# A change to a kernel

A Trainium2 kernel in raw Bass. Each change is traced through the code before it is run; then its result is given, and at the end why.

## The inputs

From the reference program:

~~~python
D_MODEL = 1024
BATCH = 1
SEQ = 256
DEPTH = 2
GRID_W = 64
CTX_LEN = 256
N_EVEN = (DEPTH + 1) // 2
N_ODD = DEPTH // 2
N_MOD = 6
FNET_GROUPS = 4
FNET_GROUP_DIM = 128
FNET_WIDTH = FNET_GROUPS * FNET_GROUP_DIM
NA_HEADS = 8
NA_HEAD_DIM = 64
NA_WIDTH = NA_HEADS * NA_HEAD_DIM
NA_KH_MAX = 8
NA_KW = 16
EVEN_IN_WIDTH = FNET_WIDTH + 3 * NA_WIDTH
EVEN_MIX_WIDTH = FNET_WIDTH + NA_WIDTH
GQA_Q_HEADS = 12
GQA_KV_HEADS = 3
GQA_HEAD_DIM = 64
GQA_Q_WIDTH = GQA_Q_HEADS * GQA_HEAD_DIM
GQA_KV_WIDTH = GQA_KV_HEADS * GQA_HEAD_DIM
Q_BLOCK = 128
ROPE_THETA = 10000.0
S5_GROUPS = 16
S5_GROUP_DIM = 16
S5_WIDTH = S5_GROUPS * S5_GROUP_DIM
S5_STATE = 64
S5_DT_MIN = 0.001
S5_DT_MAX = 0.1
ODD_IN_WIDTH = GQA_Q_WIDTH + 2 * GQA_KV_WIDTH + S5_WIDTH
ODD_MIX_WIDTH = GQA_Q_WIDTH + S5_WIDTH
D_FF_DENSE = 2816
N_EXPERTS = 8
TOP_K = 2
D_FF_EXPERT = 3584
EPS = 1e-6
NEG_INF = -1e30
kernel_name = 'hybrid_fourier_natten_gqa_s5_moe_dit'
~~~

The reference program's inputs, by name, type and shape:

~~~text
x: float32 [1, 256, 1024]
c: float32 [1, 1024]
ctx: float32 [1, 256, 1024]
c_ctx: float32 [1024]
ev_mod_w: float32 [1, 1024, 6144]
ev_mod_b: float32 [1, 6144]
ev_norm_mix: float32 [1, 1024]
ev_norm_ffn: float32 [1, 1024]
ev_w_in: float32 [1, 1024, 2048]
ev_q_gain: float32 [1, 64]
ev_k_gain: float32 [1, 64]
ev_rpb: float32 [1, 8, 15, 31]
ev_w_out: float32 [1, 1024, 1024]
ev_ffn_w1: float32 [1, 1024, 2816]
ev_ffn_w3: float32 [1, 1024, 2816]
ev_ffn_w2: float32 [1, 2816, 1024]
od_mod_w: float32 [1, 1024, 6144]
od_mod_b: float32 [1, 6144]
od_norm_mix: float32 [1, 1024]
od_norm_ffn: float32 [1, 1024]
od_w_in: float32 [1, 1024, 1408]
od_q_gain: float32 [1, 64]
od_k_gain: float32 [1, 64]
od_s5_a_re: float32 [1, 2, 16, 64]
od_s5_a_im: float32 [1, 2, 16, 64]
od_s5_log_step: float32 [1, 2, 16]
od_s5_b_re: float32 [1, 2, 16, 64, 16]
od_s5_b_im: float32 [1, 2, 16, 64, 16]
od_s5_c_re: float32 [1, 2, 16, 16, 64]
od_s5_c_im: float32 [1, 2, 16, 16, 64]
od_s5_d: float32 [1, 256]
od_s5_glu_w: float32 [1, 256, 256]
od_s5_glu_b: float32 [1, 256]
od_w_out: float32 [1, 1024, 1024]
od_router_w: float32 [1, 1024, 8]
od_router_b: float32 [1, 8]
od_exp_w1: float32 [1, 8, 1024, 3584]
od_exp_w3: float32 [1, 8, 1024, 3584]
od_exp_w2: float32 [1, 8, 3584, 1024]
~~~

## The kernel

This version passes the check below. Parts that the changes do not touch are left out, as marked.

~~~python
from contextlib import ExitStack
import numpy as np
import concourse.bass as bass
from concourse import mybir
F32 = mybir.dt.float32
F32R = mybir.dt.float32r
I32 = mybir.dt.int32
ALU = mybir.AluOpType
ACT = mybir.ActivationFunctionType
AX = mybir.AxisListType.X
P = 128
D = 1024
DC = D // P
SEQ = CTX = 256
GRID_W = 64
LAT_TILES, TILES = SEQ // P, (SEQ + CTX) // P
TOK = SEQ + CTX
# ... lines 18 to 30 left out
RING, HALVES, HALF = 3, 6, 2048
FG = [6, 6, 6, 4]
IN_COLS = [(1152, 256), (0, 512), (512, 256), (768, 384)]
UP_SLOTS, DOWN_SLOTS = FC // 2, 2 * len(FG)
# ... lines 35 to 40 left out
S_OUT_E, S_FFN = 28, 30
S_IN_O = S_FFN + UP_SLOTS + DOWN_SLOTS
# ... lines 43 to 49 left out
F_UNITS = 2 * (UP_SLOTS + DOWN_SLOTS)
PASSES = ((0, 0), (0, 1), (1, 0))
RES_FFN = 8 * len(FG)
# ... lines 53 to 96 left out
def build(nc, a, out):
    ctx = ExitStack()
    with ctx:
# ... lines 100 to 103 left out
        bank = [ctx.enter_context(nc.psum_tensor(f"bank{i}", [P, 512], F32)) for i in range(8)]
# ... lines 105 to 112 left out
        X = sb("X", [P, TILES, D])
# ... lines 114 to 119 left out
        with ExitStack() as dense:
# ... lines 121 to 125 left out
            hTr = ffn("hTr", [P, 2, DC, TOK], F32R)
            gTr = ffn("gTr", [P, 2, max(FG), TOK], F32R)
# ... lines 128 to 142 left out
        ss = sb("ss", [P, TILES])
        rstd = sb("rstd", [P, TILES])
# ... lines 145 to 155 left out
        xn = B[:, 0:TILES * D].rearrange("p (t d) -> p t d", t=TILES)
        hn = B[:, 0:4 * TOK * 4].rearrange("p (n t c) -> p n t c", n=4, t=TILES)
# ... lines 158 to 172 left out
        kn = B[:, 1536:3072].rearrange("p (t h b d) -> p t h b d", t=TILES, h=KVH, b=2)
        vn = B[:, 3072:3840].rearrange("p (t c) -> p t c", t=TILES)
        un = B[:, 3840:4864].rearrange("p (t c) -> p t c", t=TILES)
# ... lines 176 to 224 left out
        split_hi, split_lo, unit_done = sem("split_hi"), sem("split_lo"), sem("unit_done")
# ... lines 226 to 244 left out
        ffn_tail = sem("ffn_tail")
        up_silu, g_full, g_hi, g_lo = sem("up_silu"), sem("g_full"), sem("g_hi"), sem("g_lo")
        ht_hi, ht_lo = sem("ht_hi"), sem("ht_lo")
# ... lines 248 to 274 left out
        def part(i, h, n=HALF):
            return (WR if i == 0 else rest)[:, h % HALVES, 0:n]
# ... lines 277 to 282 left out
        for q, ks in enumerate(FG):
            for n in range(sum(FG[:q]) // 2, sum(FG[:q + 1]) // 2):
                F_SLOTS.append(("up", n))
                F_ORDER += [("up", n, m) for m in range(2)]
            for d in range(2):
                F_SLOTS.append(("down", q, d))
                F_ORDER += [("down", q, d, kh) for kh in range(2)]
        def read(i):
# ... lines 291 to 293 left out
            if i < S_FFN:
                return res_psum, 7 + i - S_OUT_E
            if i < S_IN_O:
                return unit_done, 2 * (i - S_FFN + 1)
# ... lines 298 to 300 left out
        IN_JOBS = [(n, t) for n in range(4) for t in range(LAT_TILES if n in (1, 2) else TILES)]
        ATTN_E = 2 * NA_HEADS
        def unit_width(g):
            what = F_ORDER[g]
            return HALF if what[0] == "up" else FG[what[1]] // 2 * 512
# ... lines 306 to 332 left out
        def _(sp):
# ... lines 334 to 339 left out
            for i, (what, n) in enumerate(EARLY):
# ... lines 341 to 343 left out
            for j, what in enumerate(F_SLOTS):
                if what[0] == "up":
                    load(S_FFN + j, a["ffn_up"][what[1]])
                else:
                    load(S_FFN + j, a["ffn_down"][2 * what[1] + what[2]], FG[what[1]] // 2 * 512)
            for n in range(3):
                load(S_IN_O + n, a["od_in"][n], IN_COLS[n][1] * DC // 2)
            sp.wait_ge(unit_done, F_UNITS)
# ... lines 352 to 374 left out
            def expert_half(e, n, u, wait):
                h = (2 * S_MOE + u) % HALVES
                if wait:
                    sp.wait_ge(unit_done, F_UNITS + E_UNITS * n + u - HALVES + 1)
                    sp.sem_inc(halves_reused, 1)
# ... lines 380 to 403 left out
        def _(pe):
# ... lines 405 to 465 left out
            def qk_turn_even():
                for j in range(8):
# ... lines 468 to 472 left out
                    for t in range(TILES):
# ... lines 474 to 497 left out
                        mm.then_inc(four_b, 1)
            def attention(steps, j0):
                n = len(steps)
                for r in range(n + 2):
                    if r < n:
                        q, k, keys = steps[r][0:3]
                        i = 2 * (j0 + r)
                        if i >= 2:
                            pe.wait_ge(exp_done, i - 1)
                        for h in range(2):
                            pe.matmul(bank[(i + h) % 3][:, 0:keys], q[h], k[h], start=True, stop=True).then_inc(scores[h], 1)
                        if steps is EVEN_STEPS:
                            if r == 0:
                                pe.wait_ge(four_o, 8)
                            modulation(LATE + r, (0, 1))
                    if r >= 2:
                        pe_pv(steps[r - 2], j0 + r - 2)
                    if 1 <= r <= n:
                        for h in range(2):
                            i = 2 * (j0 + r - 1) + h
                            pe.wait_ge(prob_ready, i + 1)
                            if i >= 2:
                                pe.wait_ge(pt_ready, i - 1)
                            for c in range(steps[r - 1][2] // P):
                                mm = pe.transpose(bank[3 + i % 2][:, c * P:(c + 1) * P],
                                                  prob[:, i % 3, c * P:(c + 1) * P], ident)
                            mm.then_inc(prob_turned, 1)
                        if steps is EVEN_STEPS:
                            modulation_turn(LATE + r - 1)
                    if steps is ODD_STEPS:
                        s5_step(r)
            def pe_pv(step, k):
                keys, v = step[2:4]
                pe.wait_ge(pt_ready, 2 * k + 2)
                if k >= 1:
                    pe.wait_ge(o_ready, k)
                o = bank[5][:, P * (k % 2):P * (k % 2) + P]
                for c in range(keys // P):
                    for h in range(2):
                        mm = pe.matmul(o[HALVES2[h], :], v[h][c], pT[:, k % 2, h, c * P:(c + 1) * P],
                                       start=(c == 0), stop=(c == keys // P - 1))
                        if c == keys // P - 1:
                            mm.then_inc(o_psum, 1)
            def gate_row(q, x):
                layer, m, streams = GATES[q]
                s, half = divmod(x, 2)
                k = 2 * sum(GATES[i][2] for i in range(q)) + x
                if k >= 1:
                    pe.wait_ge(gate_ready, k)
                else:
                    pe.wait_ge(four_o, 8)
                for j in range(4):
                    c = m + 4 * half + j
                    mm = pe.matmul(bank[7][:, j * P:(j + 1) * P], mod[layer][:, c, s:s + 1].to_broadcast([P, P]), ident,
                                   start=True, stop=True)
                mm.then_inc(gate_psum, 1)
            def w_out(slot0, tiles, oTv, r0, gate):
                for b in range(2 * tiles):
                    t, half = divmod(b, 2)
                    if t == 0:
                        wait_slot(pe, slot0 + half)
                    w = slot(slot0 + half).rearrange("p (k n) -> p k n", k=DC)
                    if slot0 == S_OUT_E and b == 3:
                        pe.wait_ge(mod_ready, 1)
                    if b >= 4:
                        pe.wait_ge(res_gated, r0 + b - 3)
                    for c in range(DC):
                        mm = pe.matmul(bank[3 + b % 4][:, :], oTv[:, c, t * P:(t + 1) * P],
                                       w[:, c, :], start=(c == 0), stop=(c == DC - 1))
                    mm.then_inc(res_psum, 1)
                    if b < tiles:
                        gate_row(gate, b)
            def dense_swiglu(r0):
                for u, what in enumerate(F_ORDER):
                    pe.wait_ge(split_lo, u + 1)
                    if what[0] == "up":
                        n, m = what[1:]
                        w = [part(i, 2 * S_FFN + u).rearrange("p (k n) -> p k n", k=DC) for i in range(2)]
                        if n:
                            pe.wait_ge(up_silu if m == 0 else g_full, 2 * n)
# ... lines 578 to 587 stand in the diff
                                                   stop=(c == DC - 1 and x == 2))
                    else:
                        q, d, kh = what[1:]
                        k0, ks = sum(FG[:q]), FG[q] // 2
                        w = [part(i, 2 * S_FFN + u, ks * 512).rearrange("p (k n) -> p k n", k=ks) for i in range(2)]
                        if kh == 0:
                            if d == 0 and q:
                                pe.wait_ge(res_gated, r0 + 8 * q - 4)
                            if d == 0 and q == 0:
# ... lines 597 to 612 stand in the diff
                            for t in range(TILES):
                                for x, (i, j) in enumerate(PASSES):
                                    mm = pe.matmul(bank[t + (4 if d == 0 else 0)][:, :],
                                                   gTr[:, i, c, t * P:(t + 1) * P], w[j][:, k, :],
                                                   start=(c == 0 and x == 0), stop=(c == FG[q] - 1 and x == 2))
                    mm.then_inc(unit_done, 1)
                    if u < 4:
                        gate_row(1, u)
            pe.wait_ge(cond_ready, 1)
            pe.wait_ge(cst_landed, 16)
            for s in range(4):
                modulation(s, (0, 1))
                if s:
                    modulation_turn(s - 1)
            modulation_turn(3)
            norm_turn(0)
            w_in_even()
            qk_turn_even()
            fourier()
            pe.wait_ge(qk_act, 4)
            pe.wait_ge(qk_dve, 4)
            attention(EVEN_STEPS, 0)
            pe.wait_ge(o_ready, len(EVEN_STEPS))
            pe.wait_ge(four_o, 8)
            w_out(S_OUT_E, 4, oT, 0, 0)
            norm_turn(1)
            dense_swiglu(8)
            def w_in_odd():
                wait_ht(2)
                for i, (n, t) in enumerate(IN_JOBS):
                    if t == 0:
                        wait_slot(pe, S_IN_O + n)
                    if i >= 4:
                        pe.wait_ge(*((in_copied, i + 5) if i < 8 else (in_normed, i + 1)))
                    w_ = IN_COLS[n][1]
                    h = 2 * ((S_IN_O + n) % RING)
                    w = ring[:, h:h + 2, 0:DC // 2 * w_].rearrange("p h (k n) -> p h k n", n=w_)
                    for c in range(DC):
                        mm = pe.matmul(bank[4 + i % 4][:, 0:w_], hT[:, c, t * P:(t + 1) * P], w[:, c // 4, c % 4, :],
                                       start=(c == 0), stop=(c == DC - 1))
                    mm.then_inc(in_psum, 1)
            def turn_odd():
                for jj in range(6):
                    j = 8 + jj
                    if jj == 0:
                        pe.wait_ge(head_ready, 12)
                    if jj == 3:
                        pe.wait_ge(head_ready, 16)
                    pe.wait_ge(qk_act if j % 2 == 0 else qk_dve, j // 2)
                    for t in range(4):
                        o = bank[j % 2][:, t * P:(t + 1) * P]
                        if jj < 3:
                            mm = pe.transpose(o, qn[:, t % 2, (2 * jj + t // 2) * P:(2 * jj + t // 2 + 1) * P], ident)
                        else:
                            mm = pe.transpose(o, kn[:, t, jj - 3, :, :].rearrange("p b d -> p (b d)"), ident)
                    mm.then_inc(qk_turned, 1)
            def s5_tables():
                pe.wait_ge(wet_landed, 16)
                for k in range(8):
                    if k == 2:
                        pe.wait_ge(in_normed, 16)
                    if k >= 3:
                        pe.wait_ge(we_dve if k % 2 else we_act, (k - 3) // 2 + 1)
                    for x in range(4):
                        mm = pe.transpose(bank[2 + k % 3][:, x * P:(x + 1) * P], w_et(2 * k + x // 2, x % 2), ident)
                    mm.then_inc(we_turned, 1)
                for g in range(S5_GROUPS):
                    if g % 8 == 0:
                        pe.wait_ge(u_act if g == 0 else u_dve, 1)
                    mm = pe.transpose(bank[6 + g // 8][:, 64 * (g % 8):64 * (g % 8) + 64], U2[:, g, :], ident[0:64, 0:64])
                    if g % 8 == 7:
                        mm.then_inc(u_turned, 1)
                pe.wait_ge(pad_ready, 1)
                pe.wait_ge(wo_landed, 16)
                for j in range(PAIRS):
                    o = bank[5][32 * (j % 4):32 * (j % 4) + 32, 240 * (j // 4):240 * (j // 4) + 240]
                    f, r = j, PAIRS + j
                    every = slice(0, P)
                    pe.matmul(o[:, 0:128], pad[:, 0, r, :], w_o(r, 0, 1, every), start=True, stop=False)
                    pe.matmul(o[:, 0:128], pad[:, 1, r, :], w_o(r, 1, 1, every), start=False, stop=False)
                    pe.matmul(o[:, 112:128], pad[:, 0, f, :], w_o(f, 0, 0, every)[:, 0:16], start=False, stop=False)
                    pe.matmul(o[:, 128:240], pad[:, 0, f, :], w_o(f, 0, 0, every)[:, 16:128], start=False, stop=False)
                    mm = pe.matmul(o[:, 112:240], pad[:, 1, f, :], w_o(f, 1, 0, every), start=False, stop=True)
                mm.then_inc(lag_psum, 1)
            def s5_local(d, js):
                if js[0] == 0:
                    if d == 0:
                        pe.wait_ge(we_act, 4)
                        pe.wait_ge(we_dve, 4)
                        pe.wait_ge(ut_act, 2)
                        pe.wait_ge(ut_dve, 2)
                    else:
                        pe.wait_ge(s5_e_used, 1)
                for j in js:
                    for i in range(2):
                        for c in range(2):
                            mm = pe.matmul(bank[6 + c][64 * i:64 * i + 64, 64 * j:64 * j + 64],
                                           W_E[:, PAIRS * d + j, c, 64 * i:64 * i + 64], UT[d][:, 2 * j + i, :],
                                           start=True, stop=True)
                if js[-1] == PAIRS - 1:
                    mm.then_inc(s5_e, 1)
            def s5_out(q):
                if q == 0:
                    pe.wait_ge(t_landed, 16 * CHUNK)
                    pe.wait_ge(s5_prev, 2)
                half = slice(64 * (q % 2), 64 * (q % 2) + 64)
                for x in range(5):
                    for j in range(4):
                        g = 4 * j + q
                        o = bank[6 + q % 2][32 * j:32 * j + 32, 128 * (q // 2):128 * (q // 2) + 128]
# ... lines 723 to 781 left out
            for o, parts in ((0, [(tri, 0)]), (8, [(one, 0), (tri, 1)]), (16, [(one, 0), (one, 1)])):
                for k, (m, t) in enumerate(parts):
# ... lines 784 to 802 left out
            def expert(e, rnd):
                n = e + NE * rnd
                g = F_UNITS + E_UNITS * n
                pe.wait_ge(xe_lo, n + 1 + rnd)
                for u in range(E_UNITS):
                    pe.wait_ge(split_lo, g + u + 1)
                    w = [part(i, 2 * S_MOE + u) for i in range(2)]
                    if u < 2 * W13_SLOTS:
                        m, kh = divmod(u, 2)
                        if kh == 0:
                            pe.wait_ge(e_gated, W13_SLOTS * n + m + 1)
                        for k in range(4):
                            for x, (i, j) in enumerate(PASSES):
                                mm = pe.matmul(bank[m % 2][:, :], xer[:, i, 4 * kh + k, :],
                                               w[j][:, 512 * k:512 * k + 512],
                                               start=(kh == 0 and k == 0 and x == 0),
                                               stop=(kh == 1 and k == 3 and x == 2))
                        mm.then_inc(unit_done, 1)
                        if kh == 1 and m >= 1:
                            turn_hidden(n, m - 1)
                    else:
                        v = u - 2 * W13_SLOTS
                        pe.wait_ge(heT_lo, 2 + W13_SLOTS * n + v + 1)
                        for k in range(2):
                            c = 2 * v + k
                            for h in range(2):
                                for x, (i, j) in enumerate(PASSES):
# ... lines 830 to 832 left out
                        mm.then_inc(unit_done, 1)
# ... lines 834 to 882 left out
        def _(act):
# ... lines 884 to 899 left out
            def squares(q):
# ... lines 901 to 903 left out
                for t in range(tiles):
                    if q:
                        act.wait_ge(res_done, before - (tiles - 1 - t if q == 2 else 2 * (tiles - 1 - t)))
                    if q == 1 and t == TILES - 1:
# ... lines 908 to 914 left out
            def modulate(q):
                layer, sh, sc = NORMS[q][0:3]
                act.wait_ge(coef_ready, q + 1)
                for c in range(0, DC, 2):
                    act.wait_ge(xn_turned, DC * q + c + 1)
                    if q == 1 and c >= 4:
                        act.wait_ge(ht_lo, c - 3)
# ... lines 922 to 927 left out
                    for cc in (c, c + 1) if q == 1 else ():
                        act.wait_ge(ht_act if cc == c else ht_dve, (DC + cc) // 2 + 1)
                        act.activation(hTr[:, 0, cc, :], hf[:, cc % 4, :], ACT.Copy).then_inc(ht_hi, 1)
# ... lines 931 to 1006 left out
            def split(g, h):
                act.wait_ge(half_landed[h % HALVES], 16 * (h // HALVES + 1))
                if g >= HALVES:
                    act.wait_ge(unit_done, g - HALVES + 1)
                n = unit_width(g)
                act.activation(part(0, h, n), ring[:, h % HALVES, 0:n], ACT.Copy).then_inc(split_hi, 1)
            act.wait_ge(mod_turned, 24)
            for g in range(2):
                split(g, 2 * S_FFN + g)
            squares(1)
            modulate(1)
            for g in range(2, AHEAD):
                split(g, 2 * S_FFN + g)
            for u, what in enumerate(F_ORDER):
                if u + AHEAD < F_UNITS:
                    split(u + AHEAD, 2 * S_FFN + u + AHEAD)
                if what[0] == "down":
                    continue
                n, m = what[1:]
                if m == 0:
                    act.wait_ge(unit_done, u + 1)
# ... lines 1028 to 1031 left out
                else:
                    for f in range(2):
                        act.wait_ge(g_full, 2 * n + f + 1)
                        act.activation(gTr[:, 0, (2 * n + f) % max(FG), :], gf[:, f, :], ACT.Copy).then_inc(g_hi, 1)
# ... lines 1036 to 1040 left out
            for i, (n, t) in enumerate(IN_JOBS):
                act.wait_ge(in_psum, 16 + i + 1)
                ps = bank[4 + i % 4]
                if n == 0:
                    act.activation(un[:, t, :], ps[:, 0:256], ACT.Copy).then_inc(in_copied, 1)
                    continue
# ... lines 1047 to 1071 left out
            def split_unit(n, u):
                h = 2 * S_MOE + u
                act.wait_ge(half_landed[h % HALVES], 16 * (h // HALVES + 1) + n * (16 * E_UNITS // HALVES))
                act.wait_ge(unit_done, F_UNITS + E_UNITS * n + u - HALVES + 1)
                act.activation(part(0, h), ring[:, h % HALVES, :], ACT.Copy).then_inc(split_hi, 1)
# ... lines 1077 to 1090 left out
            def tasks(n, u, rnd):
                g = F_UNITS + E_UNITS * n
                if u < 2 * W13_SLOTS and u % 2 == 1:
                    m = u // 2
                    act.wait_ge(unit_done, g + u + 1)
# ... lines 1096 to 1102 left out
                if u == E_UNITS - 1:
                    act.wait_ge(unit_done, g + E_UNITS)
# ... lines 1105 to 1150 left out
        def _(dve):
# ... lines 1152 to 1170 left out
            def modulated(layer, lo, hi, norms):
# ... lines 1172 to 1187 left out
                if layer:
                    dve.sem_inc(mod_ready, 1)
# ... lines 1190 to 1196 left out
            def normed_tile(q, t):
                dve.wait_ge(square_sum, sum(NORMS[i][3] for i in range(q)) + t + 1)
                rsqrt_mean(rstd[:, t:t + 1], ss[:, t:t + 1], D)
                dve.tensor_scalar(XN(q, t), X[:, t, :], rstd[:, t:t + 1], None, ALU.mult).then_inc(xn_ready, 1)
            def modulate(q):
                layer, sh = NORMS[q][0:2]
                for c in range(1, DC, 2):
                    dve.wait_ge(xn_turned, DC * q + c + 1)
                    if q == 1 and c >= 4:
                        dve.wait_ge(ht_lo, c - 3)
# ... lines 1207 to 1212 left out
                    for cc in (c - 1, c) if q == 1 else ():
                        dve.wait_ge(ht_hi, cc + 1)
                        dve.tensor_tensor(hTr[:, 1, cc, :], hf[:, cc % 4, :], hTr[:, 0, cc, :].bitcast(F32),
                                          ALU.subtract).then_inc(ht_lo, 1)
            def gated_sum(half_tiles, r0, banks, buf, gate, wait):
                for k, (half, t) in enumerate(half_tiles):
# ... lines 1219 to 1262 left out
                dve.wait_ge(four_b, u + 1)
                if u == 0:
                    dve.wait_ge(qk_turned, 8)
                dve.tensor_copy(oT[:, g, s * SEQ:(s + 1) * SEQ], bank[6 + u % 2][:, 0:SEQ]).then_inc(four_o, 1)
            def attention(steps, j0, oTv, c0):
                n = len(steps)
                for r in range(n + 2):
                    if r < n:
                        keys, _, p, s, t = steps[r][2:7]
                        for h in range(2):
                            i = 2 * (j0 + r) + h
                            sc = bank[i % 3]
                            dve.wait_ge(scores[h], j0 + r + 1)
                            if steps is EVEN_STEPS and s == 0:
                                dve.wait_ge(bias_ready, 2 * p + h + 1)
                                dve.tensor_tensor(sc[:, 0:SEQ], sc[:, 0:SEQ], bias[(2 * p + h) % 4][:, t * SEQ:(t + 1) * SEQ],
                                                  ALU.add).then_inc(bias_used, 1)
                                dve.wait_ge(bias_used, i + 1)
                            if i >= 4:
                                dve.wait_ge(exp_done, i - 3)
                            dve.tensor_reduce(nmax[:, i % 4:i % 4 + 1], sc[:, 0:keys], AX, ALU.max,
                                              negate=True).then_inc(row_max, 1)
                        for h in range(2):
                            i = 2 * (j0 + r) + h
                            dve.wait_ge(exp_done, i + 1)
                            step(dve.reciprocal(rinv[:, i % 4:i % 4 + 1], rsum[:, i % 4:i % 4 + 1]))
                            dve.tensor_scalar(prob[:, i % 3, 0:keys], prob[:, i % 3, 0:keys], rinv[:, i % 4:i % 4 + 1],
                                              None, ALU.mult).then_inc(prob_ready, 1)
                        if steps is EVEN_STEPS:
                            modulation_row(LATE + r)
                    if r >= 2:
                        k = j0 + r - 2
                        p, s, t = steps[r - 2][4:7]
                        dve.wait_ge(o_psum, 2 * k + 2)
                        dve.tensor_copy(oTv[:, c0 + p, s * SEQ + t * P:s * SEQ + (t + 1) * P],
                                        bank[5][:, P * (k % 2):P * (k % 2) + P]).then_inc(o_ready, 1)
                    if steps is ODD_STEPS:
                        for x in (2 * r, 2 * r + 1):
                            s5_step(x)
            attention(EVEN_STEPS, 0, oT, 4)
            halves4 = [(half, t) for t in range(4) for half in range(2)]
            modulated(0, 32, 48, (1,))
            modulated(1, 0, 48, (2, 3))
            def split(g):
                h, n = 2 * S_FFN + g, unit_width(g)
                dve.wait_ge(split_hi, g + 1)
                dve.tensor_tensor(part(1, h, n), ring[:, h % HALVES, 0:n], part(0, h, n).bitcast(F32),
                                  ALU.subtract).then_inc(split_lo, 1)
            gated_sum(halves4[:2], 0, [3, 4], tmp, G, 0)
            split(0)
            gated_sum(halves4[2:4], 2, [5, 6], tmp, G, 0)
            normed_tile(1, 0)
            split(1)
            gated_sum(halves4[4:6], 4, [3, 4], tmp, G, 0)
            normed_tile(1, 1)
            gated_sum(halves4[6:], 6, [5, 6], tmp, G, 0)
            normed_tile(1, 2)
            normed_tile(1, 3)
            modulate(1)
            for g in range(2, AHEAD):
                split(g)
            for u, what in enumerate(F_ORDER):
                if u + AHEAD < F_UNITS:
                    split(u + AHEAD)
                if what[0] == "up" and what[2] == 1:
                    n = what[1]
                    dve.wait_ge(unit_done, u + 1)
                    dve.wait_ge(up_silu, 2 * n + 2)
                    if n:
                        dve.wait_ge(g_lo, 2 * n)
                    for f in range(2):
                        dve.tensor_tensor(gf[:, f, :], sil[:, f, :], bank[2 + f][:, :], ALU.mult).then_inc(g_full, 1)
                    for f in range(2):
                        c = (2 * n + f) % max(FG)
                        dve.wait_ge(g_hi, 2 * n + f + 1)
                        dve.tensor_tensor(gTr[:, 1, c, :], gf[:, f, :], gTr[:, 0, c, :].bitcast(F32),
                                          ALU.subtract).then_inc(g_lo, 1)
                if what[0] == "down" and what[3] == 1 and u < F_UNITS - 1:
                    q, d = what[1:3]
                    dve.wait_ge(unit_done, u + 1)
                    gated_sum([(d, t) for t in range(4)], 8 + 8 * q + 4 * d, [4, 5, 6, 7] if d == 0 else [0, 1, 2, 3],
                              tmpf, GF, 8)
# ... lines 1345 to 1352 stand in the diff
                heads = (0, 8, 4, 3)[n]
                w_ = heads * HD
                dve.wait_ge(in_squared, 8 + i + 1)
                dve.tensor_reduce(hss[:, 0:heads], sqo[:, i % 2, 0:w_].rearrange("p (h d) -> p h d", d=HD), AX,
                                  ALU.add).then_inc(in_summed, 1)
                dve.wait_ge(in_summed, 8 + i + 1)
                rsqrt_mean(hss[:, 0:heads], hss[:, 0:heads], HD)
                dst = (kn[:, t, :, 0, :] if n == 3 else
                       qn[:, t, 512 * (n - 1):512 * (n - 1) + w_].rearrange("p (h d) -> p h d", d=HD))
                dve.tensor_tensor(dst, bank[4 + i % 4][:, 0:w_].rearrange("p (h d) -> p h d", d=HD),
                                  hss[:, 0:heads].unsqueeze(2).to_broadcast([P, heads, HD]),
                                  ALU.mult).then_inc(in_normed, 1)
                dve.wait_ge(in_normed, 8 + i + 1)
            for k in range(0, 8, 2):
                dve.wait_ge(we_turned, k + 1)
                dve.tensor_copy(W_E[:, 2 * k:2 * k + 2, :, :].rearrange("p u c s -> p (u c s)"),
                                bank[2 + k % 3][:, :]).then_inc(we_dve, 1)
            dve.wait_ge(u_landed, 16)
            dve.tensor_copy(U2[:, 8:16, :].rearrange("p g (b n) -> p b g n", b=CHUNK),
                            U[:, :, 128:256].rearrange("p b (g n) -> p b g n", g=8)).then_inc(u_dve, 1)
            dve.wait_ge(pad_ready, 1)
            for h in range(2):
                dve.wait_ge(ut_act, h + 1)
                dve.tensor_copy(UT[1][:, 8 * h:8 * h + 8, :].rearrange("p g (s a) -> p (g s) a", s=2)[:, :, ::-1],
                                UT[0][:, 8 * h:8 * h + 8, :].rearrange("p g (s a) -> p (g s) a", s=2)).then_inc(ut_dve, 1)
            dve.wait_ge(lag_psum, 1)
            step(dve.tensor_copy(lag.rearrange("p h m -> p (h m)"), bank[5][:, 0:480]))
            for h in range(2):
                zero_lag = lag[:, h, 112:128]
                ins = dve.scalar_tensor_tensor(out=zero_lag, in0=cst[:, C_E16:C_E16 + 16],
                                               scalar=vec[:, V_D + h:V_D + h + 1], in1=zero_lag,
                                               op0=ALU.mult, op1=ALU.add)
            step(ins)
            dve.sem_inc(lag_ready, 1)
            for j in range(9, 14, 2):
                dve.wait_ge(qk_turned, j + 1)
                jj = j - 8
                dve.tensor_copy(HT[:, 512 * jj:512 * jj + 512], bank[1][:, :]).then_inc(qk_dve, 1)
            def s5_step(r):
                d, x = divmod(r, 6)
                if d < 2:
                    of = slice(PAIRS * d, PAIRS * d + PAIRS)
                    er, ei = [bank[6 + c][:, :].rearrange("p (u a) -> p u a", u=PAIRS) for c in range(2)]
                    co, si = rot[0][:, of, :], rot[1][:, of, :]
                    t0, t1 = [v.rearrange("p (u a) -> p u a", u=PAIRS) for v in vt]
                    back = slice(31, 63)
                    b = [v.rearrange("p (u a) -> p u a", u=PAIRS) for v in bt]
                    if x == 0:
                        if d == 0:
                            dve.wait_ge(rot_landed, 16)
                        dve.wait_ge(s5_e, d + 1)
                        dve.tensor_tensor(zz[0][:, of, :], er, co, ALU.mult)
                        dve.tensor_tensor(t0, ei, si, ALU.mult)
                        dve.tensor_tensor(zz[1][:, of, :], ei, co, ALU.mult)
                        step(dve.tensor_tensor(t1, er, si, ALU.mult))
                        dve.sem_inc(s5_e_used, 1)
                    if x == 1:
                        dve.tensor_tensor(zz[0][:, of, :], zz[0][:, of, :], t0, ALU.add)
                        step(dve.tensor_tensor(zz[1][:, of, :], zz[1][:, of, :], t1, ALU.subtract))
                    if 1 <= x < 4:
                        for y in ((0, 1, 2), (3, 4, 5), (6, 7))[x - 1]:
                            u = PAIRS * d + y
                            r8 = s5v[:, S_R, u:u + 1].to_broadcast([P, 64])
                            for c in range(2):
                                ins = dve.tensor_tensor_scan(zz[c][:, u, :], r8, zz[c][:, u, :], 0.0, ALU.mult, ALU.add)
                        step(ins)
                    if x == 4:
                        zr, zi, co, si = (v[:, :, back] for v in (zz[0][:, of, :], zz[1][:, of, :], co, si))
                        dve.tensor_tensor(b[0], zr, co, ALU.mult)
                        dve.tensor_tensor(b[1], zi, si, ALU.mult)
                        dve.tensor_tensor(b[2], zr, si, ALU.mult)
                        step(dve.tensor_tensor(b[3], zi, co, ALU.mult))
                    if x == 5:
                        o = [Sp[:, c, of, :] if d == 0 else Sp[:, c, of, ::-1] for c in range(2)]
                        dve.tensor_tensor(o[0], b[0], b[1], ALU.subtract)
                        step(dve.tensor_tensor(o[1], b[2], b[3], ALU.add))
                        dve.sem_inc(s5_prev, 1)
                if r == 22:
                    dve.wait_ge(glu_sig, 1)
                    dve.tensor_tensor(oTo[:, 6:8, :], y5s[:, :, :], y5[:, :, :], ALU.mult).then_inc(ssm_ready, 1)
            attention(ODD_STEPS, ATTN_E, oTo, 0)
            def split_unit(n, u):
                h = 2 * S_MOE + u
                dve.wait_ge(split_hi, F_UNITS + E_UNITS * n + u + 1)
                dve.tensor_tensor(part(1, h), ring[:, h % HALVES, :], part(0, h).bitcast(F32),
                                  ALU.subtract).then_inc(split_lo, 1)
# ... lines 1439 to 1444 left out
            normed_tile(3, 0)
            gated_sum(halves2[3:], 11 + RES_FFN, [6], tmp, G, 8)
            normed_tile(3, 1)
# ... lines 1448 to 1458 left out
            for k, (src, hot) in enumerate(((R_L, R_O1), (R_L2, R_O2))):
# ... lines 1460 to 1469 left out
            dve.sem_inc(sel_ready, 1)
# ... lines 1471 to 1483 left out
            def tasks(n, u, rnd):
                g = F_UNITS + E_UNITS * n
# ... lines 1486 to 1534 left out
            def experts(rnd):
                iota, rank = cst[:, C_IOTA:C_IOTA + P], (R_POS, R_POS2)[rnd]
                if rnd:
                    dve.sem_inc(y_lo, 2)
# ... lines 1539 to 1563 left out
            dve.sem_inc(e_gated, 2)
            dve.sem_inc(heT_lo, 2)
            dve.sem_inc(e_added, 1)
# ... lines 1567 to 1577 left out
        def _(pool):
# ... lines 1579 to 1583 left out
            def residual(half_tiles, r0, buf):
                for k, (half, t) in enumerate(half_tiles):
# ... lines 1586 to 1603 left out
            for part in LN2_PARTS:
                step(pool.tensor_scalar(V(5), V(4), -part, None, ALU.mult))
# ... lines 1606 to 1621 left out
            for part in TURN_PARTS:
                step(pool.tensor_scalar(V(20), K_, -part, None, ALU.mult))
# ... lines 1624 to 1666 left out
            def gains(n):
                for t in range(TILES):
# ... lines 1669 to 1731 left out
            for q in range(len(FG)):
# ... lines 1733 to 1743 left out
            pool.sem_inc(pad_ready, 1)
            for i, (n, t) in enumerate(IN_JOBS[4:]):
# ... lines 1746 to 1787 left out
def host_layout(inp):
# ... lines 1789 to 1794 left out
    for q, n in enumerate(("ev_norm_mix", "ev_norm_ffn", "od_norm_mix", "od_norm_ffn")):
        v[:, V_NORM + 8 * q:V_NORM + 8 * q + 8] = cols(f[n][0])
    for q, n in enumerate(("ev_mod_b", "od_mod_b")):
# ... lines 1798 to 1805 left out
    for q, n in enumerate(("ev_q_gain", "ev_k_gain", "od_q_gain", "od_k_gain")):
# ... lines 1807 to 1817 left out
    def slots(w, cols):
        x = np.zeros((len(cols), 2, P, HALF), np.float32)
        for i, (at, n) in enumerate(cols):
# ... lines 1821 to 1825 left out
    arrays.update(ev_mod=strips(f["ev_mod_w"][0]), ev_in=strips(f["ev_w_in"][0]), od_mod=strips(f["od_mod_w"][0]),
                  ev_out=strips(f["ev_w_out"][0]), od_out=strips(f["od_w_out"][0]),
                  od_in=slots(f["od_w_in"][0], IN_COLS))
# ... lines 1829 to 1831 left out
    for q, ks in enumerate(FG):
        part = f["ev_ffn_w2"][0][P * sum(FG[:q]):P * sum(FG[:q + 1])].reshape(2, ks // 2, P, 2, 512)
        down[2 * q:2 * q + 2, :, :, :ks // 2 * 512] = part.transpose(3, 0, 2, 1, 4).reshape(2, 2, P, ks // 2 * 512)
# ... lines 1835 to 1853 left out
~~~

## The check

Each version is built for the chip and then run in the instruction-level simulator with its race detector on. The run must end, and the outputs must be finite and agree with the reference within bounds. A version can fail by a data race, a semaphore race, a deadlock, NaN or inf, wrong values, a read of memory that it has not written, or a refusal by the build. The simulator fills memory that was never written with NaN and refuses most reads of bytes that still belong to an earlier tile.

## Change 1, to the kernel above

~~~diff
--- before.py
+++ after.py
@@ -578,10 +578,16 @@
                         if u and F_ORDER[u - 1][0] == "down":
                             q = F_ORDER[u - 1][1]
                             pe.wait_ge(res_gated, r0 + 8 * (q + 1))
-                        for f in range(2):
+                        if u == 0:
                             for c in range(DC):
-                                if u == 0 and f == 0:
-                                    pe.wait_ge(ht_lo, c + 1)
+                                pe.wait_ge(ht_lo, c + 1)
+                                for f in range(2):
+                                    for x, (i, j) in enumerate(PASSES):
+                                        mm = pe.matmul(bank[f][:, :], w[i][:, c, f * P:(f + 1) * P],
+                                                       hTr[:, j, c, :], start=(c == 0 and x == 0),
+                                                       stop=(c == DC - 1 and x == 2))
+                        for f in range(2) if u else ():
+                            for c in range(DC):
                                 for x, (i, j) in enumerate(PASSES):
                                     mm = pe.matmul(bank[2 * m + f][:, :], w[i][:, c, f * P:(f + 1) * P],
                                                    hTr[:, j, c, :], start=(c == 0 and x == 0),
@@ -597,16 +603,21 @@
                                 pe.wait_ge(gate_ready, 8)
                             if d == 1:
                                 pe.wait_ge(g_full, k0 + FG[q])
+                        if u == F_UNITS - 2:
+                            pe.wait_ge(split_lo, F_UNITS)
+                            both = [[part(i, 2 * S_FFN + u + x, ks * 512).rearrange("p (k n) -> p k n", k=ks)
+                                     for x in range(2)] for i in range(2)]
+                            for t in range(TILES):
+                                for c in range(FG[q]):
+                                    for x, (i, j) in enumerate(PASSES):
+                                        mm = pe.matmul(bank[t][:, :], gTr[:, i, c, t * P:(t + 1) * P],
+                                                       both[j][c // ks][:, c % ks, :],
+                                                       start=(c == 0 and x == 0), stop=(c == FG[q] - 1 and x == 2))
+                                mm.then_inc(*((ffn_tail, 1) if t < TILES - 1 else (unit_done, 2)))
+                            continue
                         if u == F_UNITS - 1:
-                            for t in range(TILES):
-                                for k in range(ks):
-                                    c = ks * kh + k
-                                    for x, (i, j) in enumerate(PASSES):
-                                        mm = pe.matmul(bank[t][:, :], gTr[:, i, c, t * P:(t + 1) * P], w[j][:, k, :],
-                                                       start=False, stop=(c == FG[q] - 1 and x == 2))
-                                if t < TILES - 1:
-                                    mm.then_inc(ffn_tail, 1)
-                        for k in range(ks) if u < F_UNITS - 1 else ():
+                            continue
+                        for k in range(ks):
                             c = ks * kh + k
                             if d == 0:
                                 pe.wait_ge(g_lo, k0 + c + 1)
@@ -1345,8 +1356,9 @@
             for t in range(TILES):
                 dve.wait_ge(*((ffn_tail, t + 1) if t < TILES - 1 else (unit_done, F_UNITS)))
                 gated_sum([(1, t)], 4 + RES_FFN + t, [t], tmpf, GF, 8)
-                if t:
-                    normed_tile(2, t - 1)
+                if t >= 2:
+                    normed_tile(2, t - 2)
+            normed_tile(2, TILES - 2)
             normed_tile(2, TILES - 1)
             modulate(2)
             for i, (n, t) in enumerate(IN_JOBS[4:]):
~~~

### Trace

1. Hunks in order.
 - Hunk 1, PE unit u=0: chunk loop `c` becomes outer and `f` inner, into `bank[f]` (banks 0 and 1), waiting `ht_lo` at c+1. Other up units keep the old `f`/`c` order through `range(2) if u else ()`.
 - Hunk 2, PE units 36 and 37: one block at u=36 waits `split_lo` 38, reads both split halves, writes banks 0..3, and increments `ffn_tail` three times and `unit_done` by 2. Unit 37 becomes `continue`.
 - Hunk 3, DVE tail: `normed_tile(2, ·)` runs one tile later.

2. Unit numbering. `FG = [6, 6, 6, 4]` sums to 22, so there are 11 up slots and 8 down slots, and `F_UNITS = 2 * (11 + 8)` = 38. The order is up 0-5, down 6-9, up 10-15, down 16-19, up 20-25, down 26-29, up 30-33, down 34-37. Unit 36 is ("down",3,1,0) and unit 37 is ("down",3,1,1), with ks = 2 and FG[3] = 4.

3. Hunk 1, accumulation. Do two interleaved groups clear each other's bits? For c=0, f=0, x=0 the start falls on bank 0; for f=1 it falls on bank 1. The Trainium skill's PSUM page says a starting matmul clears only the 2 KiB bank it writes, over its quadrants. Each group owns its bank, receives 8*3 = 24 matmuls and stops at c=7, x=2. Operands `w[i][:, c, f*P:(f+1)*P]` and `hTr[:, j, c, :]` are the old ones, and `2 * m + f` equals f at m=0. The last `mm` is c=7, f=1, x=2, and `mm.then_inc(unit_done, 1)` hangs on it. Matmuls complete in program order by the tensor engine page, so unit_done=1 covers both banks.

4. Hunk 1, readiness. Bank 1 used to begin after `ht_lo` 8; now it begins after `ht_lo` 1. Each trip reads hTr[:, 0 and 1, c], and `ht_lo` at c+1 covers both: DVE's subtract reads hTr[:, 0, cc] after `ht_hi` and increments `ht_lo` in chunk order 0,1,2,... For c=0, 4 and 7 the waits are 1, 5 and 8. ACT's wait `ht_lo, c - 3` and its DVE twin depend on nothing from unit 0, so no cycle arises.

5. Could bank 1 still hold a transpose of norm 1 not yet read by ACT or DVE? Those transposes precede the block on PE, but the lines choosing their banks are left out. Bank 0 in the passing code already began at `ht_lo` 1, when the reads of late chunks were not ordered, so any rotation through bank 0 for the late chunks would have raced before. A rotation using bank 1 without bank 0 is conceivable but no printed line shows one. Other earlier bank 1 users, such as even attention's `bank[(i + h) % 3]`, finished before `o_ready`. This remains the open risk, not a finding.

6. Hunk 2, the extra wait. Does `split_lo` 38 at u=36 deadlock? ACT's `split(37)` waits `unit_done` 37 - 6 + 1 = 32; PE has 36 by then. Its half belongs to slot j=18; the load rotates over three slots, and slot 15's `read` value is 2*(15+1) = 32, also met. ACT has no later up unit that waits past 33.

7. DVE's `split(37)` is issued at loop trip 37-AHEAD, and `range(2, AHEAD)` with the earlier splits makes AHEAD at least 2. Earlier trips require at most `unit_done` 36 (u=35, banks 4-7), which PE has posted. Pool's share serves those same d=0 sums and needs nothing from unit 36. The wait ends.

8. Hunk 2, operands. `both[i][x]` is `part(i, 60+36+x, 1024)`, halves 96%6=0 and 97%6=1. For c=0..3, `both[j][c // 2][:, c % 2, :]` matches the old `w[j][:, k, :]` with c = ks*kh+k. The comprehension's `x` and `i` do not leak. `gTr[:, i, c, ...]` is unchanged, and the d=0 units waited `g_lo` for these chunks on the same in-order engine.

9. Banks at u=36. The context wait `pe.wait_ge(g_full, k0 + FG[q])` = 18+4 = 22 stands before the block, since kh=0 and d=1. DVE's products have then read banks 2 and 3, and having waited `up_silu`, they cover ACT's reads of banks 0 and 1. For t=0..3 the start is at c=0, x=0 and the stop at c=3, x=2: 12 matmuls per bank, equal to the 6+6 of the old two units.

10. Counts. t=0,1,2 give `ffn_tail` 1,2,3; t=3 takes `unit_done` from 36 to 38. The removed pieces are unit 36's ordinary body and increment and unit 37's body and increment, so the total is unchanged. Does any waiter need 37 alone? `IN_O` loads ask 34, 36 and 38; `split_unit(0, u)` asks 33+u, so 37 at u=4, met by 38. All are greater-or-equal waits and PE is the only printed incrementer. Nobody mistakes the jump, because every matmul of both units precedes it.

11. Is `then_inc(unit_done, 2)` legal? The skill's summary says compute semaphores increment by 1 (against 16 for DMA); the kernel itself uses `dve.sem_inc(y_lo, 2)`, a different call. No printed line shows a builder check against 2, so a small refusal risk stays.

12. The `continue` statements sit in the unit loop, outside `for t`, and skip only the increment and `gate_row`, which needs u<4. Unit 37 then issues just its top `split_lo` wait. The split halves 0 and 1 are not overwritten early by ACT: its next writers come after the odd layer's `in_psum` waits, which PE posts only after unit 36.

13. Hunk 3. DVE reads bank t after `ffn_tail` t+1 while PE writes bank t+1: different banks. The last waits 38. The order becomes sums 0,1,2, norm 0, sum 3, norm 1, norm 2, norm 3. All four norms run once, in order, each gated by `square_sum`. Four consecutive sums in `tmpf` already occur in the main loop, though the inner waits are left out; consecutive sums do not depend on a norm between them. Sums no longer wait for ACT's squares, which removes an edge rather than making a cycle. The residual rows stay 36+t.

14. Weighing: no printed line breaks data, counts or progress. The riskiest new access is the early write of bank 1 at `ht_lo` 1, backed by bank 0's identical early write but not fully closed; second is the increment of 2. In the tail, `pe.wait_ge(split_lo, F_UNITS)` and the `g_full` 22 wait close the reads and banks. The forecast is a pass.

Verdict before the run: it passes the check (chance of passing: 86 in 100).

### Result

The version passed the check. It also gave the right result on a Trainium2 chip.

## Why change 1 passed

A near version failed with a semaphore race:

~~~text
SemaphoreRace: PE (I-4136) increments semaphore 108:unit_done from 36 to 38 and is not ordered after SP (I-200)'s wait for it >= 36, which can be met by PE (I-4056) (incremented it to 35), PE (I-4083) (incremented it to 36) and also by this update: on hardware the wait may pass after either.
~~~

From that version to this one:

~~~diff
--- before.py
+++ after.py
@@ -614,5 +614,5 @@
                                                        both[j][c // ks][:, c % ks, :],
                                                        start=(c == 0 and x == 0), stop=(c == FG[q] - 1 and x == 2))
-                                mm.then_inc(ffn_tail, 1)
+                                mm.then_inc(*((ffn_tail, 1) if t < TILES - 1 else (unit_done, 2)))
                             continue
                         if u == F_UNITS - 1:
@@ -649,5 +649,4 @@
             norm_turn(1)
             dense_swiglu(8)
-            pe.sem_inc(unit_done, 2)
             def w_in_odd():
                 wait_ht(2)
@@ -1356,5 +1355,5 @@
                               tmpf, GF, 8)
             for t in range(TILES):
-                dve.wait_ge(ffn_tail, t + 1)
+                dve.wait_ge(*((ffn_tail, t + 1) if t < TILES - 1 else (unit_done, F_UNITS)))
                 gated_sum([(1, t)], 4 + RES_FFN + t, [t], tmpf, GF, 8)
                 if t >= 2:
~~~

The easiest place to break is the double step of `unit_done` from 36 to 38. SP's load of `S_IN_O + 1` reuses the ring place of FFN slot 17 and waits `2 * (17 + 1)` = 36, meaning that units 34 and 35 are done.

Here the +2 rides the last matmul of the merged block, `mm.then_inc(*((ffn_tail, 1) if t < TILES - 1 else (unit_done, 2)))`. The tensor engine page says matmuls complete in program order, so this +2 lands after the increments to 35 and 36 and cannot meet the wait for 36 in their place.

The near version gave all four tiles `ffn_tail` and put the +2 in a standalone `pe.sem_inc(unit_done, 2)` after `dense_swiglu(8)`. Its message names PE I-4136 taking 36 to 38 and SP I-200's wait for 36, which that update could also meet. Landing at 34 or 35, it would give 36 or 37 before unit 35 finished.

The deciding rule is on the PSUM page: an increment on a sequencer instruction may fire while earlier matmuls are in flight, so it belongs on the producing matmul. `pe.sem_inc` is a semaphore op, which that page lists among the sequencer-only instructions, and the message reports it as unordered. The near version on a chip: not run.

The trace in hindsight. Step 10 decided it: "every matmul of both units precedes it", with step 3's in-order completion, is what the near version lost. It asked only about 37, though, and did not test whether the +2 could meet the wait for 36.

Step 7 names a wrong trip: "Earlier trips require at most unit_done 36 (u=35". `split(37)` opens trip 37-AHEAD, at the latest trip 35, so earlier trips end at u=34 and ask at most 34. The conclusion stands. Step 12's "skip only the increment and `gate_row`" is false: both `continue` statements also skip the ordinary `for k in range(ks):` loop, which lost its guard, as step 10 had it. Step 13's "Sums no longer wait for ACT's squares" is false for sum 3, which still follows `normed_tile(2, 0)` and its `square_sum` wait; the change only loosens that order.

The pass settles step 11's doubt about an increment of 2 on a matmul, and shows no fault reported for step 5's early bank 1 write, where the transposes' banks are left out. Step 13 also leaned on left-out lines inside `gated_sum`.

To carry over. When PE units are merged and their semaphore counts posted together, check that the combined increment sits on the last matmul or on a drain rather than on a standalone increment with no wait for those matmuls before it, and test it against every wait on that semaphore that it could meet, the value before the jump included.
